# A change to a kernel

A Trainium2 kernel in Tile for eight cores. Each change is traced through the code before it is run; then its result is given, and at the end why.

## The inputs

From the reference program:

~~~python
D_MODEL = 1024
BATCH = 1
SEQ = 256
DEPTH = 1
HEAD_DIM = 128
H_DELTA = D_MODEL // HEAD_DIM
DK_DELTA = HEAD_DIM
DV_DELTA = HEAD_DIM
CONV_WIDTH = 4
CHUNK = 64
H_DIFF = D_MODEL // HEAD_DIM
DH_DIFF = HEAD_DIM // 2
DV_DIFF = HEAD_DIM
Q_BLOCK = 128
N_BUCKETS = 32
MAX_DISTANCE = 128
N_EXPERTS = 32
TOP_K = 4
D_FF = D_MODEL
SWIGLU_LIMIT = 7.0
SWIGLU_ALPHA = 1.702
EXPERT_BLOCK = 256
EPS = 1e-6
W_DELTA_QK = H_DELTA * DK_DELTA
W_DELTA_V = H_DELTA * DV_DELTA
W_DIFF_QK = H_DIFF * 2 * DH_DIFF
W_DIFF_V = H_DIFF * DV_DIFF
CONV_CH = 2 * W_DELTA_QK + W_DELTA_V
IN_SPLITS = (W_DELTA_QK, W_DELTA_QK, W_DELTA_V, W_DELTA_V, H_DELTA, H_DELTA,
             W_DIFF_QK, W_DIFF_QK, W_DIFF_V, D_MODEL, D_MODEL)
D_IN = sum(IN_SPLITS)
kernel_name = 'hybrid_gdn_diffattn_moe_block'
_drawn_inputs = setup_float32
def setup_float32(seed: int = 0) -> dict:
    key = jax.random.key(0)
    ks = jax.random.split(key, 24)
    def nrm(k, shape, scale):
        return scale * jax.random.normal(k, shape, jnp.float32)
    dt = jnp.exp(jax.random.uniform(ks[5], (DEPTH, H_DELTA), jnp.float32, math.log(1e-3), math.log(1e-1)))
    return {
        'x': nrm(ks[0], (BATCH, SEQ, D_MODEL), 1.0),
        'g_mix': 1.0 + nrm(ks[1], (DEPTH, D_MODEL), 0.02),
        'w_in': nrm(ks[2], (DEPTH, D_MODEL, D_IN), D_MODEL ** -0.5),
        'b_gate': nrm(ks[3], (DEPTH, 2, D_MODEL), 0.1),
        'conv_w': nrm(ks[4], (DEPTH, CONV_WIDTH, CONV_CH), CONV_WIDTH ** -0.5),
        'a_log': jnp.log(jax.random.uniform(ks[6], (DEPTH, H_DELTA), jnp.float32, 1.0, 16.0)),
        'dt_bias': dt + jnp.log(-jnp.expm1(-dt)),
        'g_delta_out': 1.0 + nrm(ks[7], (DEPTH, DV_DELTA), 0.02),
        'q_norm': 1.0 + nrm(ks[8], (DEPTH, DH_DIFF), 0.02),
        'k_norm': 1.0 + nrm(ks[9], (DEPTH, DH_DIFF), 0.02),
        'lambda_q1': nrm(ks[10], (DEPTH, DH_DIFF), 0.1),
        'lambda_k1': nrm(ks[11], (DEPTH, DH_DIFF), 0.1),
        'lambda_q2': nrm(ks[12], (DEPTH, DH_DIFF), 0.1),
        'lambda_k2': nrm(ks[13], (DEPTH, DH_DIFF), 0.1),
        'g_subln': 1.0 + nrm(ks[14], (DEPTH, DV_DIFF), 0.02),
        'rel_bias': nrm(ks[15], (N_BUCKETS, H_DIFF), 0.5),
        'w_o': nrm(ks[16], (DEPTH, D_MODEL, D_MODEL), D_MODEL ** -0.5),
        'g_ffn': 1.0 + nrm(ks[17], (DEPTH, D_MODEL), 0.02),
        'w_router': nrm(ks[18], (DEPTH, D_MODEL, N_EXPERTS), D_MODEL ** -0.5),
        'b_router': nrm(ks[19], (DEPTH, N_EXPERTS), 0.01),
        'w_up': nrm(ks[20], (DEPTH, N_EXPERTS, D_MODEL, 2 * D_FF), D_MODEL ** -0.5),
        'b_up': nrm(ks[21], (DEPTH, N_EXPERTS, 2 * D_FF), 0.02),
        'w_down': nrm(ks[22], (DEPTH, N_EXPERTS, D_FF, D_MODEL), D_FF ** -0.5),
        'b_down': nrm(ks[23], (DEPTH, N_EXPERTS, D_MODEL), 0.02),
    }
def setup_float32(seed=0):
    import zlib
    import numpy as np
    out = dict(_drawn_inputs(seed))
    spreads = {}
    factors = {'lambda_q1': 5.385, 'b_up': 5.65, 'b_down': 6.483, 'g_delta_out': 3.145}
    for name, (base, spread) in spreads.items():
        noise = np.random.default_rng([zlib.crc32(name.encode()), seed]).standard_normal(out[name].shape)
        drawn = base * np.exp(spread * noise) if base else spread * noise
        out[name] = __import__('jax').numpy.asarray(drawn.astype(out[name].dtype))
    for name, factor in factors.items():
        out[name] = (out[name] * factor).astype(out[name].dtype)
    return out
def setup_inputs():
    return {k: jnp.asarray(v).astype(jnp.bfloat16) for k, v in setup_float32(0).items()}
~~~

## The kernel

This version passes the check below. Parts that the changes do not touch are left out, as marked.

~~~python
from contextlib import ExitStack
import numpy as np
import ml_dtypes
import concourse.bass as bass
from concourse import mybir
BF = mybir.dt.bfloat16
HF = mybir.dt.float16
F32 = mybir.dt.float32
A = mybir.AluOpType
ACT = mybir.ActivationFunctionType
AX = mybir.AxisListType
ET = mybir.EngineType
EPS = 1e-6
ALL = [list(range(8))]
CAP = 64
# ... lines 16 to 33 left out
def _consts():
# ... lines 35 to 55 left out
    s4 = np.zeros((4, 2, 4, CAP), np.float32)
    for k in range(4):
        s4[k, 0, k, :] = 1
        s4[k, 1, k, :] = 2
    bf = ml_dtypes.bfloat16
    return _pack(keep), _pack(mixc), oh.astype(bf), s4.reshape(4, 8 * CAP).astype(bf), np.eye(128).astype(np.float16)
def kernel(tc, ins, outs):
    nc = tc.nc
    V, S, T, G, SP = nc.vector, nc.scalar, nc.tensor, nc.gpsimd, nc.sync
# ... lines 65 to 69 left out
    h_s4 = nc.inline_tensor(cs4, name="cst_s4")
    h_id = nc.inline_tensor(cid, name="cst_id")
    pid = nc.partition_id()
    def dep(a, b):
        tc.add_manual_dep(
            a.ins, b.ins.name,
# ... lines 76 to 86 stand in the diff
        ident = sb([128, 128], HF, "ident")
        identb = sb([128, 128], BF, "identb")
        xo = sb([32, 1024], BF, "xo")
        bup = sb([4, 2048], BF, "bup")
# ... lines 91 to 101 stand in the diff
        wrg = sb([128, 8, 32], F32, "wrg")
        br = sb([32, 32], BF, "br")
        mst = ExitStack()
        cur[0] = mst.enter_context(tc.sbuf_pool(name="mx", bufs=1))
        def ckc(n):
            a, b = koff[n]
            return CK[:, a:b]
        CM = sb([128, cm.shape[1]], HF, "CM")
# ... lines 110 to 125 stand in the diff
        for t in range(2):
            SP.dma_start(out=x_sb[:, t, :], in_=ins["x"][0, t * 128:(t + 1) * 128, :])
        S.dma_start(out=ident[:], in_=h_id[:])
        S.dma_start(out=rows[0:8, :], in_=ins["g_mix"].rearrange("o (k c) -> (o k) c", k=8))
# ... lines 130 to 144 stand in the diff
        SP.dma_start(out=wba[:], in_=w3[:, :, 4096:4112])
        for i in range(3, 9):
            load_wi(i)
        adt = sb([128, 2], BF, "adt")
        G.dma_start(out=adt[:, 0:1], in_=ins["a_log"][:, :].partition_broadcast(128)[:, 0, :])
        G.dma_start(out=adt[:, 1:2], in_=ins["dt_bias"][:, :].partition_broadcast(128)[:, 0, :])
        lmb = sb([128, 4, 64], BF, "lmb")
        rb = sb([32, 1], BF, "rb")
        G.dma_start(out=rb[:], in_=ins["rel_bias"][:, :])
        oh = sb([32, 384], BF, "oh")
        G.dma_start(out=oh[:], in_=h_oh[:])
        for i, n in enumerate(["lambda_q1", "lambda_q2", "lambda_k1", "lambda_k2"]):
            G.dma_start(out=lmb[:, i, :], in_=ins[n][:, :].partition_broadcast(128)[:, 0, :])
        wo = sb([128, 1024], BF, "wo")
        d = SP.dma_start(out=wo[:], in_=ins["w_o"][0])
        dep(d, chain[-3])
        chain.append(d)
        for t in range(2):
            G.dma_start(out=xo[t * 16:(t + 1) * 16, :], in_=ins["x"][0, bass.ds(pid * 16 + t * 128, 16), :])
        wr = sb([128, 8, 32], BF, "wr")
        G.dma_start(out=wr[:], in_=ins["w_router"][0].rearrange("(k p) e -> p k e", p=128))
        G.dma_start(out=br[:], in_=ins["b_router"][:, :].partition_broadcast(32)[:, 0, :])
        G.dma_start(out=bup[:], in_=ins["b_up"][0])
        G.dma_start(out=bdn[:], in_=ins["b_down"][0])
        G.dma_start(out=s4[:].rearrange("k a c -> k (a c)"), in_=h_s4[:])
        wu = [[[None] * 2 for _ in range(4)] for _ in range(4)]
        wd = [[None] * 4 for _ in range(4)]
        def bulk(e):
            src = ins["w_up"][0, e].rearrange("(h k p) c -> h p k c", p=128, k=4)
            for pr in range(2):
                for kh in range(2):
                    for b in range(2):
                        c = pr * 2 + b
                        w = wp.tile([128, 4, 512], BF, name=f"wu{e}_{c}_{kh}", tag="w")
                        d = SP.dma_start(out=w[:], in_=src[kh][:, :, c * 512:(c + 1) * 512])
                        dep(d, chain[-3])
                        chain.append(d)
                        wu[e][c][kh] = w
            for c in range(4):
                w = wp.tile([128, 2, 1024], BF, name=f"wd{e}_{c}", tag="w")
                d = SP.dma_start(out=w[:], in_=ins["w_down"][0, e, c * 256:(c + 1) * 256, :].rearrange("(k p) c -> p k c", p=128))
                dep(d, chain[-3])
                chain.append(d)
                wd[e][c] = w
        bulk(0)
        bulk(1)
        trif = sb([128, 256], F32, "trif")
        epsT = sb([128, 1], F32, "epsT")
        one1 = sb([1, 128], HF, "one1")
        xpad = sb([128, 3, 260], HF, "xpad")
# ... lines 195 to 206 stand in the diff
            S.activation(e, e, ACT.Exp, scale=-1.0)
            S.activation(e, e, ACT.Ln, bias=1.0)
            S.activation(e, e, ACT.Exp, scale=-1.0)
        def rsq(dst, src, scale):
            S.activation(dst, src, ACT.Ln, bias=epsT[:, 0:1], scale=scale)
# ... lines 212 to 295 stand in the diff
            ATm = sb([128, 7, 2, 128], HF, "ATm")
            for n in range(2):
                V.tensor_tensor(ATm[:, n], AT[:, 0:3:2, :], cc(f"m{n}").unsqueeze(1).to_broadcast([128, 2, 128]), A.mult)
            for n in range(3, 7):
                G.tensor_tensor(ATm[:, n], AT[:, 0:3:2, :], cc(f"m{n}").unsqueeze(1).to_broadcast([128, 2, 128]), A.mult)
            TTc, Tc = [None, None], [None, None]
            def ev(c, dst, src):
                if c == 0:
                    V.tensor_copy(dst, src)
                else:
                    S.copy(dst, src)
            for c in range(2):
                pP = bank([128, 128], F32, f"pP0{c}")
                T.matmul(pP[:], lhsT=ident[:], rhs=ident[:], start=True, stop=False)
                T.matmul(pP[:], lhsT=ATm[:, 0, c, :], rhs=ident[:], start=False, stop=True)
                TTc[c] = sb([128, 128], HF, f"TT0{c}", tag=f"TT{c}", bufs=2)
# ... lines 312 to 322 stand in the diff
                    pP = bank([128, 128], F32, f"pP{n}{c}")
                    T.matmul(pP[:], lhsT=ident[:], rhs=ident[:], start=True, stop=False)
# ... lines 325 to 341 stand in the diff
                    if n < 6:
                        T.matmul(p2[:, 0, :], lhsT=TTc[c][:], rhs=IP[c][:], start=True, stop=True)
                        Tc[c] = sb([128, 128], HF, f"T{n}{c}", tag=f"T{c}", bufs=2)
                    T.matmul(p2[:, 1, :], lhsT=IP[c][:], rhs=TTc[c][:], start=True, stop=True)
                    TTc[c] = sb([128, 128], HF, f"TT{n}{c}", tag=f"TT{c}", bufs=2)
                    if n < 6:
# ... lines 348 to 353 stand in the diff
            T.matmul(pw1[:, 0, :], lhsT=TTc[0][:], rhs=v2[:, 0, :], start=True, stop=True)
            T.matmul(pw1[:, 1, :], lhsT=nA[:], rhs=TTc[1][:], start=True, stop=True)
            S.copy(BT[:], pw1[:, 1, :])
            V.tensor_copy(ww[:, 0, :], pw1[:, 0, :])
            pw2 = bank([128, 128], F32, "pw2")
            T.matmul(pw2[:], lhsT=TTc[1][:], rhs=v2[:, 1, :], start=True, stop=False)
            yield
# ... lines 361 to 363 left out
            T.matmul(po[:], lhsT=ww[:, 0, :], rhs=QKT[:, 0:2, :], start=True, stop=False)
            yield
            T.matmul(po[:, 128:256], lhsT=ww[:, 1, :], rhs=QKT[:, 2, :], start=False, stop=True)
            so = sb([128, 256], BF, "so")
            S.activation(so[:], po[:], ACT.Square)
            og1 = sb([128, 256], F32, "og1")
            V.tensor_tensor(og1[:], po[:], G1[:], A.mult)
            yield
            pno = bank([128, 256], F32, "pno")
            T.matmul(pno[:], lhsT=ckc("ones"), rhs=so[:], start=True, stop=True)
            rno = sb([128, 256], F32, "rno")
            rsq(rno[:], pno[:], 1.0 / 128)
            yield
# ... lines 377 to 383 stand in the diff
                    T.matmul(px[:], lhsT=mixT[:, t * 128:(t + 1) * 128], rhs=wo[:, h * 512:(h + 1) * 512], start=True, stop=True)
                    if h == 0:
                        V.tensor_copy(part[:, t, h * 512:(h + 1) * 512], px[:])
                    else:
                        S.copy(part[:, t, h * 512:(h + 1) * 512], px[:])
            sh["part"] = part
        def decay():
            V.tensor_copy(trif[:, 0:128], cc("tri"))
            pba = bank([128, 2, 16], F32, "pba")
            for t in range(2):
                for k in range(8):
                    T.matmul(pba[:, t, :], lhsT=hT[:, k, t * 128:(t + 1) * 128], rhs=wba[:, k, :], start=(k == 0), stop=(k == 7))
            ba = sb([128, 2, 2], F32, "ba")
            for t in range(2):
                V.tensor_scalar(ba[:, t, :].unsqueeze(2), pba[:, t].rearrange("p (b h) -> p b h", b=2)[:, :, bass.ds(pid, 1)], rs[:, t:t + 1], None, A.mult)
# ... lines 399 to 405 left out
            V.tensor_scalar(av[:], ba[:, :, 1], adf[:, 1:2], None, A.add)
            V.tensor_scalar(beta[:], ba[:, :, 0], -40.0, None, A.max)
            S.activation(ab[:], av[:], ACT.Abs)
            S.activation(ab[:], ab[:], ACT.Exp, scale=-1.0)
            S.activation(ea[:], adf[:, 0:1], ACT.Exp)
            S.activation(ab[:], ab[:], ACT.Ln, bias=1.0)
            V.scalar_tensor_tensor(gg[:], av[:], 0.0, ab[:], A.max, A.add)
            V.tensor_scalar(gg[:], gg[:], ea[:, 0:1], -1.0, A.mult, A.mult)
            gb2 = sb([128, 2, 128], F32, "gb2")
            for t in range(2):
                V.tensor_copy(gb2[:, t, :], gg[:, t:t + 1].to_broadcast([128, 128]))
            yield
            sig(beta[:])
# ... lines 419 to 426 left out
            E = sb([128, 3, 128], F32, "E")
            sh["E"] = E
            V.tensor_scalar(E[:, 0:2, :].rearrange("p a b -> p (a b)"), pg[:, 0:256], gcc[:, 0:1], 0.0, A.subtract, A.min)
            V.tensor_scalar(E[:, 2, :], pg[:, 128:256], gcc[:, 1:2], 0.0, A.subtract, A.min)
            S.activation(E[:], E[:], ACT.Exp)
            yield
            V.scalar_tensor_tensor(E[:, 0, :], E[:, 0, :], beta[:, 0:1], cc("tri"), A.mult, A.mult)
            V.tensor_scalar(E[:, 1, :], E[:, 1, :], beta[:, 0:1], None, A.mult)
            V.scalar_tensor_tensor(E[:, 2, :], E[:, 2, :], beta[:, 1:2], cc("tri"), A.mult, A.mult)
            yield
        def side():
            pf = bank([1, 384], F32, "pf")
            T.matmul(pf[:], lhsT=rb[:], rhs=oh[:], start=True, stop=True)
            fb = sb([1, 384], HF, "fb")
            V.tensor_copy(fb[:], pf[:])
            V.memset(fb[:, 256:384], -60000.0)
            fd = nc.dram_tensor("fd_scratch", [1, 384], HF)
            fw = G.dma_start(out=fd[:, :], in_=fb[:])
# ... lines 445 to 457 stand in the diff
                yield
                proj(pd[:], slot, range(4, 8))
                V.tensor_tensor(qks[:, i, :], pd[:], rsb[:], A.mult)
                yield
            sqd = sb([128, 2, 256], BF, "sqd")
            S.activation(sqd[:], qks[:], ACT.Square)
# ... lines 464 to 470 stand in the diff
                V.scalar_tensor_tensor(qkd[:, i, :], qks[:, i, :], qkg[:, i:i + 1], rnd[:, i, :], A.mult, A.mult)
            yield
# ... lines 473 to 479 stand in the diff
            for t in range(2):
                S.activation(vd[:, t, :], pvd[:, t, :], ACT.Copy, scale=rs[:, t:t + 1])
            mx = sb([128, 2, 2], F32, "mx")
            zs = sb([128, 2, 2], F32, "zs")
            P1 = sb([128, 2, 384], F32, "P1", tag="s3")
            for m in range(2):
# ... lines 486 to 493 left out
                yield
                for t, sl in enumerate([slice(0, 128), slice(128, 384)]):
                    S.activation(P1[:, m, sl], pS[:, sl], ACT.Exp, bias=mx[:, m, t:t + 1], accum_out=zs[:, m, t:t + 1])
                yield
# ... lines 498 to 501 left out
            V.tensor_reduce(ld[:], lp[:], AX.X, A.add)
            S.activation(ld[:], ld[:], ACT.Exp)
            V.tensor_scalar(nlam[:], ld[:, 0:1], ld[:, 1:2], 0.2, A.subtract, A.add)
            V.reciprocal(zs[:], zs[:])
            V.tensor_scalar(zs[:, 1, :], zs[:, 1, :], nlam[:, 0:1], -1.0, A.mult, A.mult)
            yield
            at = sb([128, 384], HF, "at")
            for t, sl in enumerate([slice(0, 128), slice(128, 384)]):
                V.tensor_scalar(P1[:, 1, sl], P1[:, 1, sl], zs[:, 1, t:t + 1], None, A.mult)
                V.scalar_tensor_tensor(at[:, sl], P1[:, 0, sl], zs[:, 0, t:t + 1], P1[:, 1, sl], A.mult, A.add)
                yield
            pat = bank([128, 3, 128], HF, "pat")
# ... lines 514 to 522 left out
            S.activation(sod[:], pod[:], ACT.Square)
            yield
            pnod = bank([128, 256], F32, "pnod")
            T.matmul(pnod[:], lhsT=ckc("ones"), rhs=sod[:], start=True, stop=True)
            od = sb([128, 256], F32, "od")
            rod = sb([128, 256], F32, "rod")
            rsq(rod[:], pnod[:], 1.0 / 128)
            V.tensor_tensor(od[:], pod[:], rod[:], A.mult)
            sh["od"] = od
            yield
            za = sb([128, 256], F32, "za")
            sg = sb([128, 3, 256], F32, "sg", tag="s3")
            for q in range(3):
                pz = bank([128, 256], F32, f"pz{q}")
                proj(pz[:], 6 + q, range(0, 4))
                yield
                proj(pz[:], 6 + q, range(4, 8))
                if q == 0:
                    V.tensor_tensor(za[:], pz[:], rsb[:], A.mult)
                    V.tensor_scalar(sg[:, 0, :], za[:], -40.0, None, A.max)
                else:
                    V.tensor_tensor(sg[:, q, :], pz[:], rsb[:], A.mult)
                    V.tensor_scalar(sg[:, q, :], sg[:, q, :], rowT[:, 29 + q:30 + q], -40.0, A.add, A.max)
                yield
            sig(sg[:])
            yield
            V.scalar_tensor_tensor(za[:], za[:], rowT[:, 32:33], sg[:, 0, :], A.mult, A.mult)
            V.tensor_tensor(G1[:], za[:], sg[:, 1, :], A.mult)
# ... lines 551 to 573 stand in the diff
            c.wait_inc(c.sems[0], inc, acquire=[recv[:]])
        pxt = bank([128, 8, 2, 16], F32, "pxt")
        for k in range(8):
            T.matmul(pxt[:, k], lhsT=xo[:, k * 128:(k + 1) * 128], rhs=ident[0:32, 0:32], start=(k == 0), stop=False)
        for k in range(8):
            for t in range(2):
                T.matmul(pxt[:, k, t, :], lhsT=recv[:, t, k * 128:(k + 1) * 128], rhs=ckc("sel16"), start=False, stop=(k == 7 and t == 1))
# ... lines 581 to 587 stand in the diff
            T.matmul(pxr[h][:], lhsT=ident[0:32, 0:32], rhs=xo[:, sl], start=True, stop=False)
            for t in range(2):
                T.matmul(pxr[h][:], lhsT=ckc(f"selr{t}"), rhs=recv[:, t, sl], start=False, stop=(t == 1))
            S.activation(jr[:, sl], pxr[h][:], ACT.Square, accum_out=ssr[:, h:h + 1])
        rr = sb([32, 1], F32, "rr")
        V.tensor_scalar(rr[:], ssr[:, 0:1], ssr[:, 1:2], 1.0 / 1024, A.add, A.mult)
        S.activation(rr[:], rr[:], ACT.Ln, bias=epsT[0:32, 0:1])
        S.activation(rr[:], rr[:], ACT.Exp, scale=-0.5)
        plg = bank([32, 32], F32, "plg")
        for k in range(8):
            T.matmul(plg[:], lhsT=x2T[:, k, :], rhs=wrg[:, k, :], start=(k == 0), stop=(k == 7))
        lg = sb([32, 32], F32, "lg")
        V.scalar_tensor_tensor(lg[:], plg[:], rr[:, 0:1], br[:], A.mult, A.add)
# ... lines 601 to 608 left out
        S.activation(ex[:], lg[:], ACT.Exp, bias=nm[:, 0:1])
        S.activation(hrow[:, 512:1024], pxr[1][:], ACT.Copy, scale=rr[:, 0:1])
        V.tensor_tensor(lr[:], lr[:], lg[:], A.not_equal)
        esum = sb([32, 1], F32, "esum")
        V.scalar_tensor_tensor(ex[:], ex[:], 1.0, lr[:], A.mult, A.mult, accum_out=esum[:])
# ... lines 614 to 623 left out
        cur[0] = st.enter_context(tc.sbuf_pool(name="moe", bufs=1, reuse_waits="tile"))
        wl = sb([128, 2, 4], F32, "wl")
        for t in range(2):
            V.tensor_copy(wl[:, t, :], hgf[:, t, bass.ds(pid * 4 + 512, 4)])
        mk = sb([128, 2, 4], BF, "mk")
        V.tensor_scalar(mk[:], wl[:], 0.0, None, A.is_gt)
        ppos = bank([128, 2, 4], F32, "ppos")
        T.matmul(ppos[:, 0, :], lhsT=ckc("su"), rhs=mk[:, 0, :], start=True, stop=True)
        T.matmul(ppos[:, 1, :], lhsT=ckc("ones"), rhs=mk[:, 0, :], start=True, stop=False)
        T.matmul(ppos[:, 1, :], lhsT=ckc("su"), rhs=mk[:, 1, :], start=False, stop=True)
        posm = sb([128, 2, 4], F32, "posm")
        V.scalar_tensor_tensor(posm[:], ppos[:], 1.0, mk[:], A.add, A.mult)
        Pm = sb([128, 2, 4, CAP], BF, "Pm")
        Pw = sb([128, 2, 4, 2, CAP], BF, "Pw")
        for t in range(2):
            for e in range(4):
                V.tensor_scalar(Pm[:, t, e, :], ckc("iota"), posm[:, t, e:e + 1], None, A.is_equal)
        xsT = sb([128, 8, 4, CAP], BF, "xsT")
        for k in range(8):
# ... lines 643 to 710 stand in the diff
            c.wait_inc(c.sems[0], inc, acquire=[recv2[:]])
        orow = sb([32, 1024], BF, "orow")
        for h in range(2):
            sl = slice(h * 512, (h + 1) * 512)
            pr2 = bank([32, 512], F32, f"pr2{h}")
            for t in range(2):
                T.matmul(pr2[:], lhsT=ckc(f"selr{t}"), rhs=recv2[:, t, sl], start=(t == 0), stop=(t == 1))
            V.tensor_tensor(orow[:, sl], pr2[:], x2r[:, sl], A.add)
        with tc.collective(replica_groups=ALL, shared_outs=[og[:]], sems=1) as c:
            inc = c.remote_dma_broadcast_einops(og[:], orow[:], remote_sem=c.sems[0],
                                                repeat="R (t p) f -> S (R p) t f", sizes={"p": 16})
            c.wait_inc(c.sems[0], inc, acquire=[og[:]])
        for t in range(2):
            (SP if t == 0 else S).dma_start(out=out[0, t * 128:(t + 1) * 128, :], in_=og[:, t, :])
~~~

## The check

Each version is built for the chip and then run in the instruction-level simulator with its race detector on. The run must end, and the outputs must be finite and agree with the reference within bounds. A version can fail by a data race, a semaphore race, a deadlock, NaN or inf, wrong values, a read of memory that it has not written, or a refusal by the build. The simulator fills memory that was never written with NaN and refuses most reads of bytes that still belong to an earlier tile. Tile gives a tile its slot at its first write; tiles of one tag take their slots in the order in which the code first writes them, while other ready work may be reordered; a deadlock over slots is found when the kernel is built.

## Change 1, to the kernel above

~~~diff
--- before.py
+++ after.py
@@ -76,11 +76,13 @@
             mybir.DependencyInfo(mybir.DependencyClass.Sync, mybir.DependencyReason.DATA), reason="order")
     with ExitStack() as st:
         cp = st.enter_context(tc.sbuf_pool(name="cp", bufs=1))
-        wp = st.enter_context(tc.sbuf_pool(name="wp", bufs=22))
+        wp = st.enter_context(tc.sbuf_pool(name="wp", bufs=28))
         cur = [cp]
         ps = st.enter_context(tc.psum_pool(name="ps", bufs=1))
         def sb(shape, dt, name, tag=None, bufs=None):
             return cur[0].tile(shape, dt, name=name, tag=tag or name, bufs=bufs)
+        def big(shape, dt, name):
+            return wp.tile(shape, dt, name=name, tag="w")
         def bank(shape, dt, name, tag="b", bufs=8):
             return ps.tile(shape, dt, name=name, tag=tag, bufs=bufs)
         CK = sb([128, ck.shape[1]], HF, "CK")
@@ -91,11 +93,8 @@
         bdn = sb([4, 1024], BF, "bdn")
         s4 = sb([4, 8, CAP], BF, "s4")
         rowT = sb([128, 40], F32, "rowT")
-        recv = sb([128, 2, 1024], HF, "recv")
         hgf = sb([128, 2, 544], F32, "hgf")
         hg = hgf[:].rearrange("p t f -> p (t f)").bitcast(BF).rearrange("p (t f) -> p t f", t=2)
-        recv2 = sb([128, 2, 1024], BF, "recv2")
-        og = sb([128, 2, 1024], BF, "og")
         x2r = sb([32, 1024], F32, "x2r")
         hrowf = sb([32, 544], F32, "hrowf")
         hrow = hrowf[:].bitcast(BF)
@@ -110,16 +109,18 @@
         def cc(n):
             a, b = moff[n]
             return CM[:, a:b]
-        x_sb = sb([128, 2, 1024], BF, "x_sb", tag="x4")
-        rows = sb([34, 128], BF, "rows")
-        wi = sb([128, 9, 8, 128], BF, "wi")
-        offs = [0, 1024, 2048, 5136, 4112, 6160, 3072, 7184, 8208]
+        x_sb = sb([128, 2, 1024], BF, "x_sb", tag="x4", bufs=2)
+        rows = sb([8, 128], BF, "rows")
+        rowsB = sb([26, 128], BF, "rowsB")
+        wib = [big([128, 2, 8, 128], BF, f"wi{i}") for i in range(5)]
+        wi = [wib[i // 2][:, i % 2] for i in range(9)]
+        offs = [1024, 0, 2048, 5136, 4112, 6160, 3072, 7184, 8208]
         w3 = ins["w_in"][0].rearrange("(k p) c -> p k c", p=128)
         wba = sb([128, 8, 16], BF, "wba")
         cw = ins["conv_w"][0]
         chain = []
         def load_wi(i):
-            d = SP.dma_start(out=wi[:, i], in_=w3[:, :, bass.ds(pid * 128 + offs[i], 128)])
+            d = SP.dma_start(out=wi[i], in_=w3[:, :, bass.ds(pid * 128 + offs[i], 128)])
             if len(chain) >= 3:
                 dep(d, chain[-3])
             chain.append(d)
@@ -130,15 +131,15 @@
         S.preload_act_table_set("natural_log_exp_and_others")
         load_wi(0)
         load_wi(1)
-        G.dma_start(out=rows[8:16, :], in_=ins["g_ffn"].rearrange("o (k c) -> (o k) c", k=8))
-        for g in range(3):
-            G.dma_start(out=rows[18 + 4 * g:22 + 4 * g, :], in_=cw[:, bass.ds(pid * 128 + g * 1024, 128)])
+        for g in (1, 0, 2):
+            G.dma_start(out=rowsB[4 * g:4 + 4 * g, :], in_=cw[:, bass.ds(pid * 128 + g * 1024, 128)])
+        G.dma_start(out=rowsB[12:20, :], in_=ins["g_ffn"].rearrange("o (k c) -> (o k) c", k=8))
         for i, n in enumerate(["q_norm", "k_norm"]):
             for m in range(2):
-                G.dma_start(out=rows[16 + i:17 + i, m * 64:(m + 1) * 64], in_=ins[n][:, :])
-        G.dma_start(out=rows[30:32, :], in_=ins["b_gate"][0, :, bass.ds(pid * 128, 128)])
-        G.dma_start(out=rows[32:33, :], in_=ins["g_delta_out"][:, :])
-        G.dma_start(out=rows[33:34, :], in_=ins["g_subln"][:, :])
+                G.dma_start(out=rowsB[20 + i:21 + i, m * 64:(m + 1) * 64], in_=ins[n][:, :])
+        G.dma_start(out=rowsB[22:24, :], in_=ins["b_gate"][0, :, bass.ds(pid * 128, 128)])
+        G.dma_start(out=rowsB[24:25, :], in_=ins["g_delta_out"][:, :])
+        G.dma_start(out=rowsB[25:26, :], in_=ins["g_subln"][:, :])
         G.dma_start(out=CM[:], in_=h_m[:])
         G.dma_start(out=CK[:], in_=h_k[:])
         load_wi(2)
@@ -195,12 +196,12 @@
         ident2 = sb([128, 2, 128], HF, "ident2")
         dg = sb([128, 12, 128], HF, "dg")
         qkg = sb([128, 2], F32, "qkg")
-        hT = sb([128, 8, 256], HF, "hT")
+        hT = sb([128, 8, 256], HF, "hT", tag="x4", bufs=2)
         ss = sb([128, 2], F32, "ss")
         rs = sb([128, 2], F32, "rs")
         rsd = sb([128, 2, 128], F32, "rsd")
         rsb = sb([128, 256], F32, "rsb")
-        jk = sb([128, 1024], BF, "jk", tag="f2", bufs=4)
+        jk = sb([128, 1024], BF, "jk", tag="f2", bufs=3)
         G1 = sb([128, 256], F32, "G1")
         G2 = sb([128, 256], F32, "G2")
         def sig(e):
@@ -212,84 +213,139 @@
             S.activation(dst, dst, ACT.Exp, scale=-0.5)
         def proj(dst, i, ks=range(8)):
             for k in ks:
-                T.matmul(dst, lhsT=wi[:, i, k, :], rhs=hT[:, k, :], start=(k == 0), stop=(k == 7))
+                T.matmul(dst, lhsT=wi[i][:, k, :], rhs=hT[:, k, :], start=(k == 0), stop=(k == 7))
         sh = {}
+        idf = sb([128, 128], F32, "idf")
+        def conv(g):
+            pc = bank([128, 256], F32, f"pc{g}")
+            for j in range(4):
+                T.matmul(pc[:], lhsT=dg[:, g * 4 + j, :], rhs=xpad[:, g, j:j + 256], start=(j == 0), stop=(j == 3))
+            return pc
+        def silu_a(g, pc):
+            th = sb([128, 256], F32, f"th{g}")
+            V.tensor_scalar(th[:], pc[:], -40.0, None, A.max)
+            S.activation(th[:], th[:], ACT.Exp, scale=-1.0)
+            sh[f"th{g}"] = th
+        def l2(src, dst, n):
+            sq = sb([128, 256], BF, f"sq{n}")
+            S.activation(sq[:], src[:], ACT.Square)
+            pn = bank([128, 256], F32, f"pn{n}")
+            T.matmul(pn[:], lhsT=ckc("ones"), rhs=sq[:], start=True, stop=True)
+            yield
+            rn = sb([128, 256], F32, f"rn{n}")
+            rsq(rn[:], pn[:], 1.0)
+            yield
+            V.tensor_tensor(dst[:], src[:], rn[:], A.mult)
+        def qv():
+            V.tensor_tensor(xpad[:, 0, 3:259], sh["pjq"][:], rsb[:], A.mult)
+            pc = conv(0)
+            yield
+            silu_a(0, pc)
+            yield
+            th = sh["th0"]
+            S.activation(th[:], th[:], ACT.Ln, bias=1.0)
+            S.activation(th[:], th[:], ACT.Exp, scale=-1.0)
+            yield
+            sq_ = sb([128, 256], F32, "sq_")
+            V.tensor_tensor(sq_[:], th[:], pc[:], A.mult)
+            yield
+            qn = sb([128, 256], HF, "qn")
+            yield from l2(sq_, qn, "q")
+            yield
+            pkq = bank([128, 3, 128], F32, "pkq")
+            kn = sh["kn"]
+            T.matmul(pkq[:, 0:2, :], lhsT=kn[:, 0:128], rhs=qn[:], start=True, stop=True)
+            T.matmul(pkq[:, 2, :], lhsT=kn[:, 128:256], rhs=qn[:, 128:256], start=True, stop=True)
+            yield
+            QKT = sb([128, 3, 128], HF, "QKT")
+            V.scalar_tensor_tensor(QKT[:], pkq[:], 128 ** -0.5, sh["E"][:], A.mult, A.mult)
+            sh["QKT"] = QKT
+            yield
+            pj = bank([128, 256], F32, "pjv")
+            proj(pj[:], 2)
+            yield
+            V.tensor_tensor(xpad[:, 2, 3:259], pj[:], rsb[:], A.mult)
+            pc = conv(2)
+            yield
+            silu_a(2, pc)
+            yield
+            th = sh["th2"]
+            S.activation(th[:], th[:], ACT.Ln, bias=1.0)
+            S.activation(th[:], th[:], ACT.Exp, scale=-1.0)
+            yield
+            sv = sb([128, 256], HF, "sv")
+            V.tensor_tensor(sv[:], th[:], pc[:], A.mult)
+            yield
+            v2 = sb([128, 2, 128], HF, "v2")
+            nA = sb([128, 128], HF, "nA")
+            pv = bank([128, 3, 128], HF, "pv")
+            for t in range(2):
+                T.transpose(out=pv[:, t, :], in_=sv[:, t * 128:(t + 1) * 128], identity=ident[:])
+            T.transpose(out=pv[:, 2, :], in_=sh["AT"][:, 1, :], identity=ident[:])
+            yield
+            V.tensor_copy(v2[:], pv[:, 0:2, :])
+            S.activation(nA[:], pv[:, 2, :], ACT.Copy, scale=-1.0)
+            sh["v2"], sh["nA"] = v2, nA
+            yield
         def main():
             V.memset(epsT[:], EPS)
             V.memset(trif[:, 128:256], 1.0)
             V.memset(xpad[:, :, 0:3], 0.0)
             V.memset(one1[:], 1.0)
             V.tensor_copy(identb[:], ident[:])
+            V.tensor_copy(idf[:], ident[:])
             pr = bank([128, 34], BF, "pr")
-            T.transpose(out=pr[:, 0:8], in_=rows[0:8, :], identity=identb[0:8, 0:8])
+            T.transpose(out=pr[:, 0:8], in_=rows[:], identity=identb[0:8, 0:8])
             V.tensor_copy(rowT[:, 0:8], pr[:, 0:8])
             pT = [bank([128, 4, 256], BF, f"pT{kk}") for kk in range(2)]
             for t in range(2):
                 for k in range(8):
                     T.transpose(out=pT[k // 4][:, k % 4, t * 128:(t + 1) * 128], in_=x_sb[:, t, k * 128:(k + 1) * 128], identity=identb[:])
-            S.activation(jk[:], x_sb[:, 0, :], ACT.Square, accum_out=ss[:, 0:1])
+            for t in range(2):
+                S.activation(jk[:], x_sb[:, t, :], ACT.Square, accum_out=ss[:, t:t + 1])
             for k in range(8):
                 gk = rowT[:, k:k + 1]
-                if k % 2 == 0:
+                if k not in (3, 6):
                     V.tensor_scalar(hT[:, k, :], pT[k // 4][:, k % 4, :], gk, None, A.mult)
                 else:
                     S.activation(hT[:, k, :], pT[k // 4][:, k % 4, :], ACT.Copy, scale=gk)
-            S.activation(jk[:], x_sb[:, 1, :], ACT.Square, accum_out=ss[:, 1:2])
             rsq(rs[:], ss[:], 1.0 / 1024)
-            idf = sb([128, 128], F32, "idf")
-            V.tensor_copy(idf[:], ident[:])
             for t in range(2):
                 V.tensor_scalar(rsd[:, t, :], idf[:], rs[:, t:t + 1], None, A.mult)
-            pqk = [bank([128, 256], F32, f"pj{g}") for g in range(3)]
-            proj(pqk[0][:], 0)
+            pj = bank([128, 256], F32, "pjk")
+            proj(pj[:], 0)
             prs = bank([128, 256], F32, "prs")
             T.matmul(prs[:], lhsT=trif[:, 128:256], rhs=rsd[:].rearrange("p a b -> p (a b)"), start=True, stop=True)
-            V.tensor_copy(rsb[:], prs[:])
-            yield
-            pr2 = bank([128, 34], BF, "pr2")
-            T.transpose(out=pr2[:], in_=rows[:], identity=identb[0:34, 0:34])
-            V.tensor_copy(rowT[:, 8:34], pr2[:, 8:34])
-            proj(pqk[1][:], 1)
-            V.tensor_tensor(xpad[:, 0, 3:259], pqk[0][:], rsb[:], A.mult)
-            for j in range(12):
-                (V if j < 8 else G).tensor_scalar(dg[:, j, :], ident[:], rowT[:, 18 + j:19 + j], None, A.mult)
-            V.tensor_tensor(xpad[:, 1, 3:259], pqk[1][:], rsb[:], A.mult)
-            pc = bank([128, 2, 256], F32, "pcqk")
-            for g in range(2):
-                for j in range(4):
-                    T.matmul(pc[:, g, :], lhsT=dg[:, g * 4 + j, :], rhs=xpad[:, g, j:j + 256], start=(j == 0), stop=(j == 3))
-            th = sb([128, 2, 256], F32, "th", tag="f2", bufs=4)
-            V.tensor_scalar(th[:], pc[:], -40.0, None, A.max)
-            proj(pqk[2][:], 2)
-            V.tensor_tensor(xpad[:, 2, 3:259], pqk[2][:], rsb[:], A.mult)
-            sig(th[:])
-            yield
-            pcv = bank([128, 256], F32, "pcv")
-            for j in range(4):
-                T.matmul(pcv[:], lhsT=dg[:, 8 + j, :], rhs=xpad[:, 2, j:j + 256], start=(j == 0), stop=(j == 3))
-            thv = sb([128, 256], F32, "thv")
-            V.tensor_scalar(thv[:], pcv[:], -40.0, None, A.max)
-            sqk = sb([128, 2, 256], F32, "sqk", tag="f2", bufs=4)
-            V.tensor_tensor(sqk[:], th[:], pc[:], A.mult)
-            yield
-            sq = sb([128, 2, 256], BF, "sq")
-            S.activation(sq[:], sqk[:], ACT.Square)
-            pn = bank([128, 2, 256], F32, "pn")
-            T.matmul(pn[:], lhsT=ckc("ones"), rhs=sq[:], start=True, stop=True)
-            yield
-            rn = sb([128, 2, 256], F32, "rn", tag="f2", bufs=4)
-            rsq(rn[:], pn[:], 1.0)
-            yield
-            qkn = sb([128, 2, 256], HF, "qkn")
-            V.tensor_tensor(qkn[:], sqk[:], rn[:], A.mult)
-            qn, kn = qkn[:, 0, :], qkn[:, 1, :]
-            sig(thv[:])
+            S.copy(rsb[:], prs[:])
+            pjq = bank([128, 256], F32, "pjq")
+            proj(pjq[:], 1)
+            sh["pjq"] = pjq
+            V.tensor_tensor(xpad[:, 1, 3:259], pj[:], rsb[:], A.mult)
+            prB = bank([128, 26], BF, "prB")
+            T.transpose(out=prB[:], in_=rowsB[:], identity=identb[0:26, 0:26])
+            V.tensor_copy(rowT[:, 8:34], prB[:])
+            for j in (4, 5, 6, 7):
+                V.tensor_scalar(dg[:, j, :], ident[:], rowT[:, 8 + j:9 + j], None, A.mult)
+            for j in (0, 1, 2, 3, 8, 9, 10, 11):
+                G.tensor_scalar(dg[:, j, :], ident[:], rowT[:, 8 + j:9 + j], None, A.mult)
+            sk = sb([128, 256], F32, "sk")
+            pc = conv(1)
+            silu_a(1, pc)
+            yield
+            S_ = sh["th1"]
+            S.activation(S_[:], S_[:], ACT.Ln, bias=1.0)
+            S.activation(S_[:], S_[:], ACT.Exp, scale=-1.0)
+            yield
+            V.tensor_tensor(sk[:], S_[:], pc[:], A.mult)
+            yield
+            kn_t = sb([128, 256], HF, "kn_t")
+            for _ in l2(sk, kn_t, "k"):
+                yield
+            sh["kn"] = kn_t
+            kn = kn_t
             pkk = bank([128, 3, 128], F32, "pkk")
-            T.matmul(pkk[:, 0:2, :], lhsT=kn[:, 0:128], rhs=kn, start=True, stop=True)
+            T.matmul(pkk[:, 0:2, :], lhsT=kn[:, 0:128], rhs=kn[:], start=True, stop=True)
             T.matmul(pkk[:, 2, :], lhsT=kn[:, 128:256], rhs=kn[:, 128:256], start=True, stop=True)
-            pkq = bank([128, 3, 128], F32, "pkq")
-            T.matmul(pkq[:, 0:2, :], lhsT=kn[:, 0:128], rhs=qn, start=True, stop=True)
-            T.matmul(pkq[:, 2, :], lhsT=kn[:, 128:256], rhs=qn[:, 128:256], start=True, stop=True)
             E = sh["E"]
             AT = sb([128, 3, 128], HF, "AT")
             V.tensor_tensor(AT[:], pkk[:], E[:], A.mult)
@@ -312,11 +368,8 @@
                 V.tensor_tensor(TTc[c][:], ident[:], ATm[:, 0, c, :], A.add)
                 Tc[c] = sb([128, 128], HF, f"T0{c}", tag=f"T{c}", bufs=2)
                 ev(c, Tc[c][:], pP[:])
-            QKT = sb([128, 3, 128], HF, "QKT")
             V.tensor_tensor(ATm[:, 2], AT[:, 0:3:2, :], cc("m2").unsqueeze(1).to_broadcast([128, 2, 128]), A.mult)
-            v2 = sb([128, 2, 128], HF, "v2")
-            sv = sb([128, 256], HF, "sv")
-            nA = sb([128, 128], HF, "nA")
+            sh["AT"] = AT
             for n in range(1, 7):
                 IP = [None, None]
                 for c in range(2):
@@ -325,17 +378,6 @@
                     T.matmul(pP[:], lhsT=ATm[:, n, c, :], rhs=Tc[c][:], start=False, stop=True)
                     IP[c] = sb([128, 128], HF, f"IP{n}{c}", tag=f"IP{c}", bufs=2)
                     ev(c, IP[c][:], pP[:])
-                if n == 1:
-                    V.scalar_tensor_tensor(QKT[:], pkq[:], 128 ** -0.5, E[:], A.mult, A.mult)
-                elif n == 2:
-                    V.tensor_tensor(sv[:], thv[:], pcv[:], A.mult)
-                elif n == 3:
-                    pv = bank([128, 3, 128], HF, "pv")
-                    for t in range(2):
-                        T.transpose(out=pv[:, t, :], in_=sv[:, t * 128:(t + 1) * 128], identity=ident[:])
-                    T.transpose(out=pv[:, 2, :], in_=AT[:, 1, :], identity=ident[:])
-                    V.tensor_copy(v2[:], pv[:, 0:2, :])
-                    S.activation(nA[:], pv[:, 2, :], ACT.Copy, scale=-1.0)
                 yield
                 for c in range(2):
                     p2 = bank([128, 2, 128], F32, f"pT{n}{c}")
@@ -348,6 +390,7 @@
                         ev(c, Tc[c][:], p2[:, 0, :])
                     ev(c, TTc[c][:], p2[:, 1, :])
                 yield
+            v2, nA, QKT = sh["v2"], sh["nA"], sh["QKT"]
             ww = sb([128, 2, 128], HF, "ww")
             BT = sb([128, 128], HF, "BT")
             pw1 = bank([128, 2, 128], F32, "pw1")
@@ -377,7 +420,7 @@
             V.tensor_tensor(og1[:], og1[:], rno[:], A.mult)
             mixT = sb([128, 256], HF, "mixT")
             V.tensor_tensor(mixT[:], og1[:], sh["od"][:], A.add)
-            part = sb([128, 2, 1024], HF, "part", tag="x4")
+            part = sb([128, 2, 1024], HF, "part", tag="x4", bufs=2)
             for t in range(2):
                 for h in range(2):
                     px = bank([128, 512], F32, f"px{t}{h}")
@@ -445,13 +488,13 @@
             Hk = sb([128, 256], HF, "Hk")
             fr = G.dma_start(out=Hk[:], in_=bass.AP(fd, 0, [[1, 128], [1, 256]]))
             dep(fr, fw)
-            V.tensor_scalar(qkg[:, 0:1], rowT[:, 16:17], 0.125, None, A.mult)
-            V.tensor_copy(qkg[:, 1:2], rowT[:, 17:18])
+            V.tensor_scalar(qkg[:, 0:1], rowT[:, 28:29], 0.125, None, A.mult)
+            V.tensor_copy(qkg[:, 1:2], rowT[:, 29:30])
             gs8 = sb([128, 1], F32, "gs8")
             V.tensor_scalar(gs8[:], rowT[:, 33:34], 0.8, None, A.mult)
             yield
             qkd = sb([128, 2, 256], HF, "qkd")
-            qks = sb([128, 2, 256], F32, "qks", tag="f2", bufs=4)
+            qks = sb([128, 2, 256], F32, "qks", tag="f2", bufs=3)
             for i, slot in enumerate([4, 3]):
                 pd = bank([128, 256], F32, f"pd{i}")
                 proj(pd[:], slot, range(0, 4))
@@ -464,7 +507,7 @@
             pnd = bank([128, 2, 256], F32, "pnd")
             T.matmul(pnd[:], lhsT=cc("bd"), rhs=sqd[:], start=True, stop=True)
             yield
-            rnd = sb([128, 2, 256], F32, "rnd", tag="f2", bufs=4)
+            rnd = sb([128, 2, 256], F32, "rnd", tag="f2", bufs=3)
             rsq(rnd[:], pnd[:], 1.0 / 64)
             yield
             for i in range(2):
@@ -473,7 +516,7 @@
             pvd = bank([128, 2, 128], F32, "pvd")
             for t in range(2):
                 for k in range(8):
-                    T.matmul(pvd[:, t, :], lhsT=hT[:, k, t * 128:(t + 1) * 128], rhs=wi[:, 5, k, :], start=(k == 0), stop=(k == 7))
+                    T.matmul(pvd[:, t, :], lhsT=hT[:, k, t * 128:(t + 1) * 128], rhs=wi[5][:, k, :], start=(k == 0), stop=(k == 7))
                 if t == 0:
                     yield
             vd = sb([128, 2, 128], HF, "vd")
@@ -551,23 +594,28 @@
             V.scalar_tensor_tensor(od[:], od[:], gs8[:, 0:1], sg[:, 2, :], A.mult, A.mult)
             yield
         with tc.manual_schedule(engines={ET.PE, ET.DVE, ET.Activation}):
-            m, dcy, sd = main(), decay(), side()
+            m, dcy, sd, qq = main(), decay(), side(), qv()
             next(m)
+            for _ in range(3):
+                next(dcy)
+                next(m)
+            next(qq)
+            for _ in dcy:
+                pass
             next(m)
-            next(dcy, None)
-            next(m)
-            next(dcy, None)
-            next(m)
-            next(dcy, None)
-            next(dcy, None)
-            next(m)
-            next(sd, None)
+            next(qq)
+            next(sd)
+            import itertools
+            fill = itertools.chain(qq, sd)
             for _ in m:
-                next(sd, None)
-                next(sd, None)
-                next(sd, None)
+                for _ in range(3):
+                    next(fill, None)
+            for _ in fill:
+                raise AssertionError("side work left")
         part = sh["part"]
-        G.tensor_tensor(wrg[:], wr[:], rowT[:, 8:16].unsqueeze(2).to_broadcast([128, 8, 32]), A.mult)
+        bulk(2)
+        G.tensor_tensor(wrg[:], wr[:], rowT[:, 20:28].unsqueeze(2).to_broadcast([128, 8, 32]), A.mult)
+        recv = sb([128, 2, 1024], HF, "recv", tag="x4", bufs=2)
         with tc.collective(replica_groups=ALL, shared_outs=[recv[:]], sems=1) as c:
             inc = c.remote_dma_broadcast_einops(recv[:], part[:], remote_sem=c.sems[0],
                                                 rearrange="R (S p) t f -> S (R p) t f", sizes={"p": 16})
@@ -581,7 +629,7 @@
         x2T = sb([128, 8, 32], F32, "x2T")
         V.tensor_copy(x2T[:], pxt[:].rearrange("p k t q -> p k (t q)"))
         ssr = sb([32, 2], F32, "ssr")
-        jr = sb([32, 1024], BF, "jr", tag="f2", bufs=4)
+        jr = sb([32, 1024], BF, "jr", tag="f2", bufs=3)
         pxr = [bank([32, 512], F32, f"pxr{h}") for h in range(2)]
         for h in range(2):
             sl = slice(h * 512, (h + 1) * 512)
@@ -643,68 +691,90 @@
             pgx = bank([128, 4 * CAP], F32, f"pgx{k}")
             for t in range(2):
                 T.matmul(pgx[:], lhsT=hg[:, t, k * 128:(k + 1) * 128], rhs=Pm[:, t], start=(t == 0), stop=(t == 1))
-            gk = rowT[:, 8 + k:9 + k]
+            gk = rowT[:, 20 + k:21 + k]
             if k % 2 == 0:
                 V.tensor_scalar(xsT[:, k], pgx[:], gk, None, A.mult)
             else:
                 S.activation(xsT[:, k], pgx[:], ACT.Copy, scale=gk)
-        for t in range(2):
+        part2 = sb([128, 2, 1024], BF, "part2")
+        PwT = sb([128, 4, 256], BF, "PwT")
+        def combine_weights():
+            for t in range(2):
+                for e in range(4):
+                    V.tensor_scalar(Pw[:, t, e], ckc("iota").unsqueeze(1).to_broadcast([128, 2, CAP]), posm[:, t, e:e + 1],
+                                    wl[:, t, e:e + 1], A.is_equal, A.mult)
+            pPw = bank([128, 4, 256], BF, "pPw")
             for e in range(4):
-                for dd in range(2):
-                    G.tensor_scalar(Pw[:, t, e, dd, :], ckc("iota"), posm[:, t, e:e + 1], wl[:, t, e:e + 1], A.is_equal, A.mult)
-        pPw = bank([128, 4, 256], BF, "pPw")
-        for e in range(4):
-            for t in range(2):
-                T.transpose(out=pPw[:, e, t * 128:(t + 1) * 128], in_=Pw[:, t, e, :, :].rearrange("p a b -> p (a b)"), identity=identb[:])
-        PwT = sb([128, 4, 256], BF, "PwT")
-        S.copy(PwT[:], pPw[:])
-        part2 = sb([128, 2, 1024], BF, "part2")
+                for t in range(2):
+                    T.transpose(out=pPw[:, e, t * 128:(t + 1) * 128], in_=Pw[:, t, e, :, :].rearrange("p a b -> p (a b)"), identity=identb[:])
+            S.copy(PwT[:], pPw[:])
         acc = [[None] * 2 for _ in range(2)]
-        for e in range(4):
-            actT = sb([128, 4, 128], BF, f"actT{e}", tag="actT", bufs=2)
-            for pr in range(2):
-                pu = bank([128, 512], F32, f"pu{e}{pr}")
+        actT, acs, yes = {}, {}, {}
+        def up(e, pr):
+            if pr == 0:
+                actT[e] = sb([128, 4, 128], BF, f"actT{e}", tag="actT", bufs=2)
+            pu = bank([128, 512], F32, f"pu{e}{pr}")
+            for b in range(2):
+                cb = pr * 2 + b
+                T.matmul(pu[b * 64:b * 64 + 64, :], lhsT=s4[:, e, :], rhs=bup[:, cb * 512:(cb + 1) * 512], start=True, stop=False)
+            for k in range(8):
                 for b in range(2):
-                    cb = pr * 2 + b
-                    T.matmul(pu[b * 64:b * 64 + 64, :], lhsT=s4[:, e, :], rhs=bup[:, cb * 512:(cb + 1) * 512], start=True, stop=False)
-                for k in range(8):
-                    for b in range(2):
-                        T.matmul(pu[b * 64:b * 64 + 64, :], lhsT=xsT[:, k, e, :], rhs=wu[e][pr * 2 + b][k // 4][:, k % 4, :],
-                                 start=False, stop=(k == 7))
-                gm = sb([128, 256], F32, f"gm{e}{pr}", tag="gm", bufs=2)
-                lc = sb([128, 256], F32, f"lc{e}{pr}", tag="lc", bufs=2)
-                tg = sb([128, 256], F32, f"tg{e}{pr}", tag="tg", bufs=2)
-                ac = sb([128, 256], BF, f"ac{e}{pr}", tag="ac", bufs=2)
-                V.tensor_scalar(gm[:], pu[:, 0::2], 7.0, None, A.min)
-                S.activation(tg[:], gm[:], ACT.Tanh, scale=0.851)
-                V.tensor_scalar(lc[:], pu[:, 1::2], -7.0, 7.0, A.max, A.min)
-                V.scalar_tensor_tensor(lc[:], lc[:], 1.0, gm[:], A.add, A.mult)
-                V.scalar_tensor_tensor(ac[:], tg[:], 1.0, lc[:], A.add, A.mult)
-                pat = bank([128, 2, 128], BF, f"paT{e}{pr}")
-                for j in range(2):
-                    T.transpose(out=pat[:, j, :], in_=ac[:, j * 128:(j + 1) * 128], identity=identb[:])
-                V.tensor_copy(actT[:, pr * 2:pr * 2 + 2, :], pat[:])
+                    T.matmul(pu[b * 64:b * 64 + 64, :], lhsT=xsT[:, k, e, :], rhs=wu[e][pr * 2 + b][k // 4][:, k % 4, :],
+                             start=False, stop=(k == 7))
+            gm = sb([128, 256], F32, f"gm{e}{pr}", tag="gm", bufs=2)
+            lc = sb([128, 256], F32, f"lc{e}{pr}", tag="lc", bufs=2)
+            tg = sb([128, 256], F32, f"tg{e}{pr}", tag="tg", bufs=2)
+            ac = sb([128, 256], BF, f"ac{e}{pr}", tag="ac", bufs=2)
+            V.tensor_scalar(gm[:], pu[:, 0::2], 7.0, None, A.min)
+            S.activation(tg[:], gm[:], ACT.Tanh, scale=0.851)
+            V.tensor_scalar(lc[:], pu[:, 1::2], -7.0, 7.0, A.max, A.min)
+            V.scalar_tensor_tensor(lc[:], lc[:], 1.0, gm[:], A.add, A.mult)
+            V.scalar_tensor_tensor(ac[:], tg[:], 1.0, lc[:], A.add, A.mult)
+            acs[e, pr] = ac
+        def tr(e, pr):
+            pat = bank([128, 2, 128], BF, f"paT{e}{pr}")
+            for j in range(2):
+                T.transpose(out=pat[:, j, :], in_=acs[e, pr][:, j * 128:(j + 1) * 128], identity=identb[:])
+            V.tensor_copy(actT[e][:, pr * 2:pr * 2 + 2, :], pat[:])
+        def down(e):
             py = bank([128, 512], F32, f"py{e}")
             for b in range(2):
                 T.matmul(py[b * 64:b * 64 + 64, :], lhsT=s4[:, 4 + e, :], rhs=bdn[:, b * 512:(b + 1) * 512], start=True, stop=False)
             for kt in range(8):
                 pr, hh, j = kt // 4, (kt // 2) % 2, kt % 2
+                if kt == 4:
+                    tr(e, 1)
                 for b in range(2):
-                    T.matmul(py[b * 64:b * 64 + 64, :], lhsT=actT[:, pr * 2 + j, hh * 64:hh * 64 + 64],
+                    T.matmul(py[b * 64:b * 64 + 64, :], lhsT=actT[e][:, pr * 2 + j, hh * 64:hh * 64 + 64],
                              rhs=wd[e][kt // 2][:, kt % 2, b * 512:(b + 1) * 512], start=False, stop=(kt == 7))
             ye = sb([128, 512], BF, f"ye{e}", tag="ye", bufs=2)
             S.activation(ye[:], py[:], ACT.Copy, scale=0.5)
+            yes[e] = ye
+        acc = [[None] * 2 for _ in range(2)]
+        def comb(e):
             for t in range(2):
                 for b in range(2):
                     if e == 0:
                         acc[t][b] = bank([128, 512], F32, f"acc{t}{b}")
-                    T.matmul(acc[t][b][:], lhsT=PwT[b * 64:b * 64 + 64, e, t * 128:(t + 1) * 128], rhs=ye[b * 64:b * 64 + 64, :],
+                    T.matmul(acc[t][b][:], lhsT=PwT[b * 64:b * 64 + 64, e, t * 128:(t + 1) * 128], rhs=yes[e][b * 64:b * 64 + 64, :],
                              start=(e == 0), stop=(e == 3))
-            if e < 2:
-                bulk(e + 2)
+        with tc.manual_schedule(engines={ET.PE, ET.DVE, ET.Activation}):
+            for e in range(4):
+                up(e, 0)
+                if e == 0:
+                    combine_weights()
+                    bulk(3)
+                else:
+                    comb(e - 1)
+                up(e, 1)
+                tr(e, 0)
+                down(e)
+            comb(3)
         for t in range(2):
             V.tensor_copy(part2[:, t, 0:512], acc[t][0][:])
             S.copy(part2[:, t, 512:1024], acc[t][1][:])
+        recv2 = sb([128, 2, 1024], BF, "recv2")
+        og = sb([128, 2, 1024], BF, "og")
         with tc.collective(replica_groups=ALL, shared_outs=[recv2[:]], sems=1) as c:
             inc = c.remote_dma_broadcast_einops(recv2[:], part2[:], remote_sem=c.sems[0],
                                                 rearrange="R (S p) t f -> S (R p) t f", sizes={"p": 16})
~~~

### Trace

1. The hunks in diff order.
- `wp` goes from 22 to 28 bufs, and `big` also allocates from tag `"w"`.
- `recv`, `recv2` and `og` leave `cp`.
- `wi` becomes five `"w"` tiles. `rows` splits into `rows` (8) and `rowsB` (26). `offs[0]` and `offs[1]` are swapped. `x4` gets two bufs.
- The loads into `rowsB` are reordered.
- `hT` joins `x4`, and `f2` drops to 3 bufs.
- `conv`, `silu_a`, `l2` and generator `qv` are new. `main` handles only k.
- QKT, v2 and nA move to `qv`, passed through `sh`.
- `rowT` indices change in `side` and for `g_ffn`.
- The interleaving is rewritten, `bulk(2)` moves early, and `recv` takes tag `x4`.
- The expert loop becomes `up/tr/down/comb` under `manual_schedule`, with `Pw` on VectorE.
- `recv2` and `og` are allocated last.

2. `rowT` columns. `V.tensor_copy(rowT[:, 8:34], prB[:])` puts rowsB row r in column 8+r.
- Conv rows 0..11 land in 8..19, and `rowT[:, 8 + j:9 + j]` reads them.
- g_ffn rows 12..19 land in 20..27, and `20:28` and `20 + k` read them.
- The norms land in 28 and 29, which `qkg` reads.
- b_gate lands in 30 and 31, which `29 + q` reads for q=1,2.
- g_delta_out is 32 and g_subln is 33, both unchanged. All agree.

3. Weight slots. Slot 0 now loads from offset 1024 (k). `proj(pj[:], 0)` feeds `xpad[:, 1]`, whose taps are `dg` 4..7. Slot 1 (offset 0) feeds `xpad[:, 0]` through `sh["pjq"]`. v is slot 2 into `xpad[:, 2]`. The conv row loop `(1, 0, 2)` writes at `4 * g`, so tap groups keep their order. The unused half of `wib[4]` is never read, since `wi` stops at index 8.

4. Do the `"w"` tiles lock up? Each is 4096 bytes (2·8·128·2 and 4·512·2).
- The first writes are wib 1–5, expert 0 in 6–17 and expert 1 in 18–29. With 28 slots, tile 29 (`wd1_3`) needs `wib[0]` released. Its last reader is `proj(pjq[:], 1)` in main's first segment, which needs only slots 0 and 1, already loaded.
- `bulk(2)` is 30–41 and needs tiles 2–13. Tiles 2–5 are wi, finished by `side`; 6–13 are wu0, finished by `up(0,*)`.
- `bulk(3)` is 42–53 and needs 14–25, that is wd0 and wu1, finished by `down(0)` and `up(1,*)`. Neither reads expert 2 or 3. `up(2)` waits on loads that wait on `side` and `up(0)`. There is no cycle.

5. Decay steps. `next(dcy)` has no default and runs three times. The printed decay yields are after `gb2`, after the Exp of `E`, and at the end, so at least three exist. `for _ in dcy` drains the rest before main's sixth segment reads `sh["E"]`.

6. Run the `qv` names. Its steps are 1 conv, 2 silu_a, 3 Ln/Exp, 4 sq_, 5 pn, 6 rn, 7 qn, 8 pkq, 9 QKT, 10 pjv, 11 conv(2), 12 silu_a, 13 Ln/Exp, 14 sv, 15 transposes, 16 copies.
- Two run early. After body b of `for _ in m`, 2+3b have run. Body 1 is main's sixth segment, which sets `sh["kn"]` and `sh["AT"]`. Step 8 comes after body 2 and step 15 after body 5.
- Main reads `sh["v2"]` in body 13, while step 16 is done after body 5. The early `pjq` bank is read at step 1.

7. Is `side` far enough along when main reads `G1`? Printed yields after its first step:
- 4 (pd), 2 (pnd, rnd), 1 (qkd), 1 (pvd), 4 (m loop), 1 (zs), 2 (at)
- 1 (sod), 1 (od), 6 (pz), 1 (sig), 1 last: 25.

`G1` is written in the step that ends at yield 25, so on the printed yields it takes 14+25 = 39 `next(fill)` calls. Main reads `G1` at `og1`, after 12 loop yields plus the pw2 and po yields, which is 14 bodies and 42 calls. `od` is read two bodies later, and 48 calls also satisfy the assertion. On the printed yields the margin is three calls. Lines 486–493 (run twice), 498–501 and 514–522 are left out and might hold yields. More than three with none in 361–363 would put the read before the write. The printed lines do not show that.

8. PSUM banks. The first segment uses pr, pT0, pT1, pjk, prs, pjq, prB and pc1, exactly eight, with pba taking a freed one. Across decay only pjq and pc1 are carried. In the expert part four `acc` banks stay live, beside at most two `pu`, one `py` and one `paT`: eight. Each `pu` is read by VectorE before the PE work that needs its slot. `tr(e, 1)` inside `down` writes its own bank, so the open `py` group keeps its bits. The 64-row halves of `pu` and `py` cover different quadrants, and the Trainium skill's PSUM page limits clearing to the quadrants written.

9. Rotations in the experts. `ac` has two bufs. `up(1,0)` reuses the slot read by `tr(0,0)`, and `up(1,1)` the one read by `tr(0,1)`, both issued before. `ye` for e=2 needs `comb(0)`, also earlier. `actT` for e=2 needs `down(0)`. `PwT` is written in `combine_weights` before `comb(0)`.

10. `x4` has two slots. x_sb and hT fill them, part takes the first released, recv the next. All four are 4096 bytes. Could a peer write `recv` over live hT? The last hT reader is the third pz projection, traced before `part`. `recv` is named in `shared_outs` and is first written by the collective, whose peers wait for ready signals, so the slot release precedes them. `recv2` and `og` follow the same path in the moe pool.

11. Space while mx is open. cp loses 12288 and wp gains 24576. mx loses wi 18432, f2 2048 and thv, sq, qkn 3072. It gains 9216 for th0–2, two sq, two rn, sq_, sk, qn, kn_t, plus 256 for rowsB. moe gains 8192 but its printed tiles sum to about 34 KiB, over roughly 22 KiB of printed cp and 112 KiB of wp.

12. Operand legality. GpSimd's `dg` work touches SBUF only. `Pw` on VectorE takes iota from `CK` in cp with two fp32 pointer scalars of one dtype. Its output `[128, 2, 64]` matches the broadcast. `pPw` is 2048 bytes, one bank. The bf16 transpose into `prB` has 26 columns, an even count.

13. Weighing. No printed line yields a certain fault. The riskiest new access is the `G1` read at `og1`. The 39-of-42 count closes it on the printed yields, and an unseen surplus would show as a read of unwritten memory. Next is the reuse of hT's slot for `recv`, closed by `shared_outs=[recv[:]]`. The forecast is a pass.

Verdict before the run: it passes the check (chance of passing: 77 in 100).

### Result

The version passed the check.

## Why change 1 passed

A near version deadlocked:

~~~text
concourse.bass_interp.DeadlockException: Deadlock detected!
Tile sqq_471 (needed by I-472, InstActivation from kernel.py::231) is waiting for a slot of tag 'sqq' (without tag= or offset=, a tile's tag is its name) of pool 'mx' (bufs=1); all of that tag's slots are held by sqq_468.
If the tiles on a line above must be live at the same time, raise bufs= for their tag or give some of them another tag.
Core 0, ins I-474, InstMatmult from kernel.py::233 deadlocked waiting for instruction I-472, InstActivation from kernel.py::231 to complete in instruction I-474
[cut]
~~~

From that version to this one:

~~~diff
--- before.py
+++ after.py
@@ -77,5 +77,5 @@
     with ExitStack() as st:
         cp = st.enter_context(tc.sbuf_pool(name="cp", bufs=1))
-        wp = st.enter_context(tc.sbuf_pool(name="wp", bufs=30))
+        wp = st.enter_context(tc.sbuf_pool(name="wp", bufs=28))
         cur = [cp]
         ps = st.enter_context(tc.psum_pool(name="ps", bufs=1))
@@ -110,5 +110,5 @@
             a, b = moff[n]
             return CM[:, a:b]
-        x_sb = big([128, 2, 1024], BF, "x_sb")
+        x_sb = sb([128, 2, 1024], BF, "x_sb", tag="x4", bufs=2)
         rows = sb([8, 128], BF, "rows")
         rowsB = sb([26, 128], BF, "rowsB")
@@ -197,5 +197,5 @@
         dg = sb([128, 12, 128], HF, "dg")
         qkg = sb([128, 2], F32, "qkg")
-        hT = big([128, 8, 256], HF, "hT")
+        hT = sb([128, 8, 256], HF, "hT", tag="x4", bufs=2)
         ss = sb([128, 2], F32, "ss")
         rs = sb([128, 2], F32, "rs")
@@ -247,5 +247,5 @@
             S.activation(th[:], th[:], ACT.Exp, scale=-1.0)
             yield
-            sq_ = sb([128, 256], F32, "sqq")
+            sq_ = sb([128, 256], F32, "sq_")
             V.tensor_tensor(sq_[:], th[:], pc[:], A.mult)
             yield
@@ -421,5 +421,5 @@
             mixT = sb([128, 256], HF, "mixT")
             V.tensor_tensor(mixT[:], og1[:], sh["od"][:], A.add)
-            part = big([128, 2, 1024], HF, "part")
+            part = sb([128, 2, 1024], HF, "part", tag="x4", bufs=2)
             for t in range(2):
                 for h in range(2):
@@ -616,5 +616,5 @@
         bulk(2)
         G.tensor_tensor(wrg[:], wr[:], rowT[:, 20:28].unsqueeze(2).to_broadcast([128, 8, 32]), A.mult)
-        recv = big([128, 2, 1024], HF, "recv")
+        recv = sb([128, 2, 1024], HF, "recv", tag="x4", bufs=2)
         with tc.collective(replica_groups=ALL, shared_outs=[recv[:]], sems=1) as c:
             inc = c.remote_dma_broadcast_einops(recv[:], part[:], remote_sem=c.sems[0],
~~~

The place that could most easily break is the tile name inside `qv`. `sb` uses `tag=tag or name`, and the pool `mx` has `bufs=1`. `l2(sq_, qn, "q")` names its own tile `f"sq{n}"`, which is `sqq`. The passing version names the outer tile `"sq_"`, so the two have separate slots.

They must be live together: `S.activation(sq[:], src[:], ACT.Square)` reads `sq_` and writes `sq`. `sq_` is read again by `V.tensor_tensor(dst[:], src[:], rn[:], A.mult)`, and `rn` comes from the `pn` matmul over `sq`.

The near version named the outer tile `"sqq"`. Its message says `sqq_471`, needed by activation I-472, waits for a slot of tag `sqq` (`bufs=1`) held by `sqq_468`, while matmult I-474 waits for I-472. Lines 231 and 233, counted from the hunk header, are the Square activation and the `pn` matmul of `l2`, so `sqq_471` is the `sq` of `l2`. `sqq_468` is the outer tile `sq_`, the only other tile with that tag. The slot cannot come free, because the holder's last reader depends on I-472.

The deciding rule, that a tile without a tag takes its name as tag, is in the code and in the message. The k path is safe in the same way: `"sk"` against `sqk`. The other differing hunks move `x_sb`, `hT`, `part` and `recv` from pool `wp` to tag `x4` and cut `wp` from 30 bufs to 28; they are not what the message names. The deadlock gave no program.

On a chip. No chip run of this version is shown, and a pass in the simulator leaves that open.

The trace in hindsight. The forecast was right, but no step compared the default tags of `sq_` and the `sq` inside `l2`. Step 11 counted "two sq" and `sq_` as separate tiles without testing their names, and step 13 named the `G1` read as riskiest.

Step 1's "`main` handles only k" is false: `main` still runs the q projection, `proj(pjq[:], 1)`, as step 3 uses.

The recounts of 39 against 42 calls on the printed yields, the 28-slot rotation and −1792 bytes hold. Step 7 rested on left-out lines 486–493, 498–501, 514–522 and 361–363; the pass settles that doubt for the simulator.

To carry over. When a change moves code into a helper that builds tile names from an argument, in a pool with `bufs=1` where the name is the tag, expand each name and compare it with the caller's tiles that stay live across the call.
